# A change to a kernel

A Trainium2 kernel in raw Bass. Each change is traced through the code before it is run; then its result is given, and at the end why.

## The inputs

From the reference program:

~~~python
D_MODEL = 2048
BATCH = 1
SEQ = 256
DEPTH = 1
MOBA_HEADS = 8
MOBA_HEAD_DIM = 128
MOBA_WIDTH = MOBA_HEADS * MOBA_HEAD_DIM
MOBA_BLOCK = 256
MOBA_TOPK = 3
MOBA_Q_CHUNK = 64
PARTIAL_ROPE_DIM = MOBA_HEAD_DIM // 4
MLA_HEADS = 8
MLA_NOPE_DIM = 128
MLA_ROPE_DIM = 64
MLA_V_DIM = 128
MLA_Q_RANK = 512
MLA_KV_RANK = 256
MLA_WIDTH = MLA_HEADS * MLA_V_DIM
MLA_Q_BLOCK = 128
ROPE_THETA = 500000.0
D_FF = -(-8 * D_MODEL // (3 * 256)) * 256
EPS = 1e-6
N_BRANCHES = 2
IN_SIZES = (MOBA_WIDTH, MOBA_WIDTH, MOBA_WIDTH, MLA_Q_RANK, MLA_KV_RANK, MLA_ROPE_DIM, N_BRANCHES * D_MODEL)
IN_COLS = sum(IN_SIZES)
GLA_HEADS = 4
GLA_DK = 128
GLA_DV = 256
GLA_RANK = 16
GLA_TAU = 16.0
GLA_CHUNK = 64
DIFF_HEADS = 4
DIFF_DQK = 128
DIFF_DV = 2 * DIFF_DQK
Q_BLOCK = 128
D_FF_2 = 5632
CONV_W = 3
GLA_QK = GLA_HEADS * GLA_DK
GLA_V = GLA_HEADS * GLA_DV
DIFF_QK = DIFF_HEADS * 2 * DIFF_DQK
DIFF_V = DIFF_HEADS * DIFF_DV
MIX_WIDTH = GLA_V + DIFF_V
IN_COLS_2 = sum(IN_SPLITS)
def setup_inputs(seed=0):
    out = dict(first_inputs(seed))
    for name, value in second_inputs(seed + 1).items():
        if name != "x":
            out[name + "_2"] = value
    return out
def setup_inputs(seed=0):
    import zlib
    import numpy as np
    out = dict(_drawn_inputs(seed))
    spreads = {}
    factors = {'attn_norm': 5.311,
     'q_norm': 8.0,
     'kv_norm': 8.0,
     'b_alpha_2': 2.754,
     'lambda_q1_2': 8.0,
     'conv_b_2': 4.983,
     'ffn_norm': 8.0}
    for name, (base, spread) in spreads.items():
        noise = np.random.default_rng([zlib.crc32(name.encode()), seed]).standard_normal(out[name].shape)
        drawn = base * np.exp(spread * noise) if base else spread * noise
        out[name] = __import__('jax').numpy.asarray(drawn.astype(out[name].dtype))
    for name, factor in factors.items():
        out[name] = (out[name] * factor).astype(out[name].dtype)
    return out
~~~

## The kernel

This version passes the check below. Parts that the changes do not touch are left out, as marked.

~~~python
from contextlib import ExitStack
import numpy as np
import concourse.bass as bass
from concourse import mybir
F32 = mybir.dt.float32
F32R = mybir.dt.float32r
I32 = mybir.dt.int32
ALU = mybir.AluOpType
ACT = mybir.ActivationFunctionType
AX = mybir.AxisListType
ds = bass.ds
P = 128
TT = 2
T = P * TT
W = 512
CK = 2
RING = 4
# ... lines 18 to 22 left out
KD = D // P
DT = D // W
DFF = 5632
KF = DFF // P
# ... lines 27 to 32 left out
QKV = 3 * MH * MD
# ... lines 34 to 57 left out
V_ATT, V_Q, V_KV, V_FFN, V_FIN, V_PRE2, V_PRE3, V_BAL, V_GLA, V_DIF, V_ROWS = 0, 16, 20, 22, 38, 54, 70, 86, 90, 92, 94
V_CW, V_CB = 94, 94 + 3 * KF
V_ALL = V_CB + KF
# ... lines 61 to 73 left out
        self.c0, self.g0, self.t0, self.par = c0, g0, t0, t0 % 2
# ... lines 75 to 92 left out
class Count:
    def __init__(self, start, i=0, per=0):
        self.start, self.i, self.per = start, i, per
    def at(self, k):
        if self.per == 0 or (isinstance(self.i, int) and self.i == 0):
            return self.start + k
        return self.i * self.per + (self.start + k)
    def low(self, k):
        return self.start + k + (self.per * self.i if isinstance(self.i, int) else self.per)
class Chain:
    def __init__(self, eng, sem):
        self.eng, self.sem, self.base, self.k = eng, sem, 0, 0
        self.i, self.i0, self.per = 0, 0, 0
    def loop(self, i, i0, per):
        self.base, self.k = self.base + self.k, 0
        self.i, self.i0, self.per = i, i0, per
    def end(self, turns):
        assert self.k == self.per, f"the body's chain has {self.k} steps, not {self.per}"
        self.base, self.k, self.per = self.base + turns * self.per, 0, 0
# ... lines 112 to 130 left out
def landed(n, c):
    return Count(16 * ((n.start + c) // RING + 1), n.i, 16 * n.per // RING).at(0)
def rows_of(w):
    return w.rearrange("l (k p) n -> p (l k) n", p=P)
def two_blocks(nc, a, out):
    ctx = ExitStack()
    with ctx:
# ... lines 138 to 140 left out
        def sem(name):
            return ctx.enter_context(nc.semaphore(name))
        def at(name, word, shape, dt=F32):
            return nc.alloc_sbuf_tensor_at(name, [P] + shape, dt, offset=base + 4 * word)
        xa = [at("xa_hi", A0, [KD, T], F32R), at("xa_lo", A0 + 4096, [KD, T], F32R)]
# ... lines 146 to 171 left out
        qkv = at("qkv", E0 + 8192, [TT, QKV])
# ... lines 173 to 182 left out
        raw = at("raw", R0, [RING, CK, W])
        raw_ga, hi_ga, lo_ga = (at(f"{x}_ga", R0 + w0, [RING, KD, GR * 4], dt)
                                for x, w0, dt in (("raw", 0, F32), ("hi", 4096, F32R), ("lo", 8192, F32R)))
        hi = at("hi", R0 + 4096, [RING, CK, W], F32R)
        lo = at("lo", R0 + 8192, [RING, CK, W], F32R)
# ... lines 188 to 197 left out
        ident = at("ident", m, [P]); m += P
        vec = at("vec", m, [V_ALL]); m += V_ALL + (-V_ALL) % 8
# ... lines 200 to 258 left out
        misf = [x[:, :, :].rearrange("p a b -> p (a b)") for x in mis]
        accf = [x[:, :, :].rearrange("p a b -> p (a b)") for x in acc]
        raw_in = [sem(f"raw_in{j}") for j in range(RING)]
        hi_ready = sem("hi_ready")
        lo_ready = sem("lo_ready")
# ... lines 264 to 272 left out
        t1_ok, t2_ok, t3_ok, t4_ok = sem("t1_ok"), sem("t2_ok"), sem("t3_ok"), sem("t4_ok")
        t_hi, t_lo, t_used = sem("t_hi"), sem("t_lo"), sem("t_used")
        xf_sum, xf_hi, xf_lo = sem("xf_sum"), sem("xf_hi"), sem("xf_lo")
        p1_out, v_ok, x_ok, u_ok, y_ok = sem("p1_out"), sem("v_ok"), sem("x_ok"), sem("u_ok"), sem("y_ok")
        tile_sum, gate_ok, ff_out = sem("tile_sum"), sem("gate_ok"), sem("ff_out")
# ... lines 278 to 284 stand in the diff
        table_ok = sem("table_ok")
        att_in = sem("att_in")
        att_turned = sem("att_turned")
        rows_in = sem("rows_in")
        tab_in = sem("tab_in")
# ... lines 290 to 354 left out
        PH = {}
        order = [
            ("qkv", 6, KD, 0), ("gate0", 4, KD, 0), ("cq", 1, KD, 1), ("ckv", 1, KD, 1),
# ... lines 358 to 363 left out
        for name, tiles, k, items in order:
            PH[name] = (n_chunk, n_tile, n_item, k // CK)
            n_chunk += tiles * k // CK + (name == "ffn2")
            n_tile += tiles if name != "ga" else 0
            n_item += items
        SQ = dict(x=2, c=3, h=7, f=11, x2=13, m0=17, m1=18, x3=20, g0=23, g1=24)
        X_AT = {1: (1,), 2: (2,), 3: (3,), 4: (4, 5), 5: (6, 7)}
        X3_AT = {5: (4, 5), 6: (6, 7)}
        def half_bank(h):
            return misf[h // 2 % 2][:, h % 2 * W:(h % 2 + 1) * W]
        runs, c, g = [[], []], 0, 0
        for run, stages_of in enumerate((("out", "ffn", "down"), ("ffn2", "down2"))):
            tile0 = PH[stages_of[0]][1]
            for stage in stages_of:
                first = F_FIRST if stage == "ffn2" else 0
                for i in range(first, dict(out=DT // 2, ffn=FT, ffn2=FT, down=DT // 2, down2=DT // 2)[stage]):
# ... lines 380 to 421 left out
        def gains(row, n=4):
            return [vec[:, row + q:row + q + 1] for q in range(n)]
# ... lines 424 to 431 left out
        def _(sp):
            def x_half(h):
                t, j = X_HALVES[h]
                sp.dma_start(xin[:, t, j * W:(j + 1) * W], a["x"][0][t * P:(t + 1) * P, j * W:(j + 1) * W])\
                    .then_inc(x_in[h], 16)
            def load(n, c, src):
                slot = (n.start + c) % RING
                if n.low(c) >= RING:
                    sp.wait_ge(lo_ready, n.at(c - RING + 1))
                w = src.shape[2]
                sp.dma_start(raw[:, slot, :, 0:w], src).then_inc(raw_in[slot], 16)
            def tile(n, c0, w, col, k, width=W):
                for c in range(k // CK):
                    load(n, c0 + c, w[:, CK * c:CK * c + CK, ds(col, width)])
            def plain(phase, w, col, k, n_pairs):
                n0 = PH[phase][0]
                per = 2 * k // CK
                for i in pairs(sp, n_pairs):
                    n = Count(n0, i, per)
                    if phase == "in2a":
                        for c in range(RING, k // CK):
                            load(n, c, w[:, CK * c:CK * c + CK, ds(col, W)])
                    elif phase == "qkv" and isinstance(i, int):
# ... lines 455 to 460 stand in the diff
                    tile(n, k // CK, w, (col + W) + i * (2 * W), k)
            def couple(phase, w1, w2, col1, col2, k, n_pairs):
                n0 = PH[phase][0]
                per = 2 * k // CK
                for i in pairs(sp, n_pairs):
# ... lines 466 to 468 left out
            plain("qkv", w_in, 0, KD, 3)
# ... lines 470 to 478 left out
            def pair_chunks(p):
                for k in range(p.nk):
                    for h in range(2):
                        c = p.chunk(k, h)
                        slot = f_slot[c]
                        if f_prev[c] is not None:
                            sp.wait_ge(f_used, f_prev[c] + 1)
                        else:
                            sp.wait_ge(lo_ready if slot < 2 else chunk_used, old_use(p, c))
                        w, col = {"out": (w_out, (2 * p.i + h) * W), "ffn": ((w_gate, w_up)[h], p.i * W), "down": (w_down, (2 * p.i + h) * W),
                                  "ffn2": (w_f2, h * DFF + p.i * W), "down2": (w_fo2, (2 * p.i + h) * W)}[p.stage]
                        sp.dma_start(wf_raw[:, slot, 1, :, :], w[:, CK * k:CK * k + CK, col:col + W])\
# ... lines 491 to 493 left out
            for c in range(RING):
                slot = (PH["in2a"][0] + c) % RING
                sp.wait_ge(f_used, last_in(slot // 2))
                sp.dma_start(raw[:, slot, :, :], w_in2[:, CK * c:CK * c + CK, 0:W]).then_inc(raw_in[slot], 16)
            plain("in2a", w_in2, 0, KD, 1)
            slot = PH["ga"][0] % RING
            sp.wait_ge(lo_ready, PH["ga"][0] - RING + 1)
            sp.dma_start(raw_ga[:, slot, :, 0:GR], w_in2[:, :, C2["ga"]:C2["ga"] + GR]).then_inc(raw_in[slot], 16)
            for j, col in enumerate(BESIDE):
                tile(Count(PH["in2b"][0]), j * PH["in2b"][3], w_in2, col, KD)
            for i in pairs(sp, DT // 2):
                n = Count(PH["o2"][0], i, 2 * KD // CK)
                for j in range(2):
                    col = j * W + i * (2 * W)
                    for c in range(KD // CK):
                        row = O2_ROWS[c // 2] + c % 2 * CK
                        load(n, j * KD // CK + c, w_o2[:, row:row + CK, ds(col, W)])
# ... lines 511 to 514 left out
            for t in range(TT):
                for j in range(DT):
                    sp.wait_ge(fin_ok, DT * t + j + 1)
                    sp.dma_start(out[0, t * P:(t + 1) * P, j * W:(j + 1) * W],
                                 finals[j][:, t, :]).then_inc(out_done, 16)
            sp.wait_ge(out_done, 16 * DT * TT)
        @block.tensor
        def _(pe):
            def turn(item, src, pair, blocks=4, wait=True):
                if wait:
                    pe.wait_ge(staged, stages(item))
                for kb in range(blocks):
                    for t in range(TT):
                        last = nc.tensor.transpose(mis[pair][:, kb, t * P:(t + 1) * P],
                                                   src[:, t, kb * P:(kb + 1) * P], ident[:, :])
                last.then_inc(turned, 1)
            def tile(n, c0, k, x, tile_no, par, width=W, k0=0, sides=None, hook=None, beside=None):
                for c in range(k // CK):
# ... lines 533 to 541 left out
                    pe.wait_ge(lo_ready, n.at(c0 + c + 1))
# ... lines 543 to 553 left out
            def by_token(n, c0, k, x, tile_no, par, first, halves=None, side_of=None, hook=None, half_done=None):
# ... lines 555 to 567 left out
                def chunk(c, ts, used):
                    if c == 0 and 0 in ts and tile_no.low(0) >= 2:
                        pe.wait_ge(acc_free[par], tile_no.at(0))
                    if 0 in ts:
                        pe.wait_ge(lo_ready, n.at(c0 + c + 1))
# ... lines 573 to 593 left out
            def plain(phase, k, x, n_pairs, sides=None, item=None):
                n0, t0, _, per = PH[phase]
# ... lines 596 to 603 left out
            def couple(phase, k, xs, n_pairs, hooks, sides=None, k0=(0, 0)):
                n0, t0, _, per = PH[phase]
# ... lines 606 to 611 left out
            def attention_steps(g, first, head0, b, q, k, v, rope, diff, values_in=None):
                n = due(g, first, PERIOD, 0, GH)
                if n is not None:
                    if head0 + 2 * (n - 1) > 0 and n != 1:
                        pe.wait_ge(y_done, head0 + 2 * max(n - 1, 0))
                    for s in range(2):
                        for x, src in enumerate((q, k)):
                            for t in range(TT):
                                last = nc.tensor.transpose(misf[s][:, x * T + t * P:x * T + (t + 1) * P],
                                                           src(n, s, t), ident[:, :])
# ... lines 622 to 655 left out
                if n is not None:
                    for s in range(1 if diff else 2):
                        pe.wait_ge(head_probs, head0 + 2 * n + (2 if diff else s + 1))
                        for x in range(3):
                            last = nc.tensor.transpose(misf[s][:, W + x * P:W + (x + 1) * P],
                                                       b["p"][s][:, x * P:(x + 1) * P], ident[:, :])
                        last.then_inc(probs_turned, 2 if diff else 1)
            def moba_steps(g):
                if g == MOBA_FIRST:
                    pe.wait_ge(roped, 1)
                attention_steps(g, MOBA_FIRST, 0, ab,
                                lambda n, s, t: qkv[:, t, (2 * n + s) * MD:(2 * n + s + 1) * MD],
                                lambda n, s, t: qkv[:, t, (MH + 2 * n + s) * MD:(MH + 2 * n + s + 1) * MD],
                                lambda n, s, t: qkv[:, t, (2 * MH + 2 * n + s) * MD:(2 * MH + 2 * n + s + 1) * MD],
# ... lines 670 to 679 left out
                                True, False)
            pe.wait_ge(ident_ok, 2)
            def x_item(h):
                t, j = X_HALVES[h]
                if h >= 4:
                    pe.wait_ge(x_side, h - 3)
                pe.wait_ge(x_in[h], 16)
                for kb in range(4):
                    last = nc.tensor.transpose(half_bank(h)[:, kb * P:(kb + 1) * P],
                                               xin[:, t, j * W + kb * P:j * W + (kb + 1) * P], ident[:, :])
                last.then_inc(x_turned, 1)
            def gain_vectors():
                pe.wait_ge(rows_in, 16 * 13)
                pe.wait_ge(x_side, 5)
                for j, r in enumerate((V_ROWS, 2 * KF, 2 * KF)):
                    last = nc.tensor.transpose(misf[0][:, j * P:j * P + r], rows[0:r, j, :], ident[0:r, 0:r])
                last.then_inc(rows_turned, 1)
            for _ in range(WARM):
                nc.tensor.transpose(misf[1][:, 0:P], ident[:, :], ident[:, :])
            pe.wait_ge(att_in, 16)
            nc.tensor.transpose(accf[1][:, 0:KD], rows[0:KD, 0, :], ident[0:KD, 0:KD]).then_inc(att_turned, 1)
            x_item(0)
            for _ in range(WARM):
                nc.tensor.transpose(accf[1][:, W:W + P], ident[:, :], ident[:, :])
            n0, t0, _, per = PH["qkv"]
            def head_products(c, kk, t):
                kb, slot = c * CK + kk, (n0 + c) % RING
                xh, xl = (xa[j][:, kb, t * P:(t + 1) * P] for j in range(2))
                o = acc[t0 % 2][:, t, :]
                nc.tensor.matmul(o, xh, hi[:, slot, kk, :], start=kb == 0, stop=False)
# ... lines 710 to 718 stand in the diff
                    if c == 0 and t == 0:
                        continue
                    for h in {(0, 1): (2,), (1, 0): (3,), (2, 0): (4,), (2, 1): (5,),
                              (3, 0): (6,), (3, 1): (7,)}.get((c, t), ()):
# ... lines 723 to 725 left out
                    pe.wait_ge(lo_ready, n0 + c + 1)
                    if c % 2 == 0:
                        pe.wait_ge(x_side, c + t + 1)
                    for kk in range(CK):
                        last = head_products(c, kk, t)
                last.then_inc(chunk_used, 1)
            pe.wait_ge(vec_ok, 1)
            tile(Count(n0), per, KD, xa, tiles_of(t0 + 1), (t0 + 1) % 2)
            with pe.Fori(1, 3) as i:
                for j in range(2):
                    tile(Count(n0, i, 2 * per), j * per, KD, xa, tiles_of(t0 + j, i, 2), (t0 + j) % 2)
            n0, t0, _, per = PH["gate0"]
            for j in range(4):
                tile(Count(n0), j * per, KD, xa, tiles_of(t0 + j), (t0 + j) % 2,
                     beside=lambda c, j=j: moba_steps(j * per + c))
            n0, t0, i0, per = PH["cq"]
            tile(Count(n0), 0, KD, xa, tiles_of(t0), t0 % 2, beside=lambda c: moba_steps(4 * per + c))
            n0, t0, _, per = PH["ckv"]
            tile(Count(n0), 0, KD, xa, tiles_of(t0), t0 % 2, width=W_CKV,
                 hook={4: lambda: turn(i0, stg, 0)})
            n0, t0, _, per = PH["uq"]
# ... lines 747 to 752 left out
            n0, t0, _, per = PH["ukv"]
# ... lines 754 to 756 left out
            def mla_rope():
# ... lines 758 to 760 left out
                for hp in range(MH // 2):
                    for t in range(TT):
                        nc.tensor.transpose(mis[0][:, hp, t * P:(t + 1) * P],
                                            qr[:, t, hp * P:(hp + 1) * P], ident[:, :])
                for s in range(2):
                    for t in range(TT):
                        last = nc.tensor.transpose(mis[1][:, s, t * P:(t + 1) * P], krz[:, t, s, :], ident[:, :])
                last.then_inc(krt_turned, 1)
            n0, t0, _, per = PH["gate1"]
            for j in range(4):
# ... lines 771 to 776 left out
                tile(Count(n0), j * per, KD, xa, tiles_of(t0 + j), (t0 + j) % 2, beside=beside)
            i0 = PH["branch"][2]
            n0, t0, _, per = PH["branch"]
            for i in pairs(pe, DT):
                n = Count(n0, i, 2 * per)
                if isinstance(i, int):
# ... lines 783 to 787 left out
                tile(n, per, 8, xb, tiles_of(t0 + 1, i, 2), (t0 + 1) % 2, k0=8,
                     hook=None if isinstance(i, int) else {0: lambda: turn(i + (i0 - 1), stg, 0)})
# ... lines 790 to 917 left out
            n0, t0, _, per = PH["in2a"]
# ... lines 919 to 924 left out
            pe.wait_ge(lo_ready, n1 + 1)
# ... lines 926 to 937 left out
            n0, t0, _, per = PH["in2b"]
# ... lines 939 to 1016 left out
            n0, t0, _, per = PH["o2"]
# ... lines 1018 to 1043 left out
            n0, t0, _, per = PH["ffn2"]
# ... lines 1045 to 1049 left out
            for p in run_c:
                begun = set()
                for k in range(p.nk):
# ... lines 1053 to 1064 left out
                    if p is e1 and k >= p.nk - 3:
                        continue
# ... lines 1067 to 1071 left out
            for t in range(TT):
                for k, h in sorted(last_three, key=lambda kh: kh[::-1]) if t else last_three:
# ... lines 1074 to 1076 left out
                    for kk in range(CK):
                        w2 = [wf[:, f_slot[c], j, kk, :] for j in range(2)]
                        last = product(results_of(e1)[h][t], operand(e1, 2 * k + kk, t), *w2, False,
                                       k == e1.nk - 1 and kk == 1)
# ... lines 1081 to 1083 left out
        def _(act):
            chain = Chain(act, act_chain)
            act.dma_start(rows[V_ATT:V_ATT + KD, 0, :], a["attn_norm"].rearrange("l (k p) -> (l k) p", p=P))\
                .then_inc(att_in, 16)
            def split(n, c, width=W):
                slot = (n.start + c) % RING
                act.wait_ge(raw_in[slot], landed(n, c))
                if n.low(c) >= RING:
                    act.wait_ge(chunk_used, n.at(c - RING + 1))
                nc.scalar.activation(hi[:, slot, :, 0:width], raw[:, slot, :, 0:width], ACT.Copy)\
                    .then_inc(hi_ready, 1)
# ... lines 1095 to 1097 left out
            def side_hi(item, dst, kb, gain=None, pair=0, blocks=4):
                act.wait_ge(turned, item + 1)
                if gain is None:
                    for half in range(2):
                        last = nc.scalar.activation(dst[0][:, ds(kb + 2 * half, 2), :],
                                                    mis[pair][:, 2 * half:2 * half + 2, :], ACT.Copy)
                else:
                    for j in range(blocks):
                        last = nc.scalar.activation(dst[0][:, ds(kb + j, 1), :], mis[pair][:, j:j + 1, :],
                                                    ACT.Copy, scale=gain[j])
# ... lines 1108 to 1110 left out
            def ev(dst, par, scale, width=W):
                nc.scalar.activation(dst, acc[par][:, 0, 0:width], ACT.Copy, scale=scale)\
# ... lines 1113 to 1115 left out
            def half_hi(h, halves, dst, turned_ok, hi_ok, row):
                t, j = halves[h]
                act.wait_ge(turned_ok, h + 1)
                for q in range(4):
                    last = nc.scalar.activation(dst[0][:, 4 * j + q, t * P:(t + 1) * P],
                                                half_bank(h)[:, q * P:(q + 1) * P], ACT.Copy,
                                                scale=vec[:, row + 4 * j + q:row + 4 * j + q + 1])
                last.then_inc(hi_ok, 1)
            def x_hi(h):
# ... lines 1125 to 1133 stand in the diff
                    for c in range(per):
                        if isinstance(i, int) and j == 0:
                            for h in X_AT.get(c, ()):
                                x_hi(h)
                            if c >= 6:
                                t = c - 6
                                square(xin[:, t, :], junk[:, t, :], ss_x[:, t:t + 1]).then_inc(squares, 1)
# ... lines 1141 to 1146 stand in the diff
                            last.then_inc(cs_ok, 1)
                        if c == LEAD and (j == 1 or not isinstance(i, int)):
# ... lines 1149 to 1159 stand in the diff
                n = due(g, first, PERIOD, 2, GH)
                if n is not None:
                    for s in range(2):
                        act.wait_ge(head_turned, head0 + 2 * n + s + 1)
                        if n:
                            act.wait_ge(head_scores, head0 + 2 * n + s - 1)
                        nc.scalar.activation(b["qk"][s][:, :, :].rearrange("p a b -> p (a b)"),
                                             misf[s][:, 0:W], ACT.Copy).then_inc(head_qk, 1)
# ... lines 1168 to 1177 left out
                if n is not None:
                    for s in range(1 if diff else 2):
# ... lines 1180 to 1182 left out
                        nc.scalar.activation(b["pt"][s][:, :], misf[s][:, W:W + 384], ACT.Copy)\
# ... lines 1184 to 1189 left out
            def head_out(n, s, head0=MH):
                nc.scalar.activation(xb[0][:, head0 + 2 * n + s, :], misf[s][:, 0:T], ACT.Copy).then_inc(y_hi, 1)
            def moba_out(n, s):
                head_out(n, s, 0)
            def sigmoid(par, col):
                for t in range(TT):
                    nc.scalar.activation(gates[:, t, col:col + W], acc[par][:, t, :], ACT.Sigmoid,
                                         scale=rs_x[:, t:t + 1]).then_inc(acc_free[par], 1)
            n0, t0, _, per = PH["gate0"]
            n = Count(n0)
            for c in range(5 * per):
                if c == LEAD:
                    results(n, -1)
                    ev(qkv[:, 0, 5 * W:], (t0 - 1) % 2, rs_x[:, 0:1])
# ... lines 1204 to 1220 left out
            for c in range(6):
                if c == LEAD:
# ... lines 1223 to 1227 left out
                    nc.scalar.activation(kr[:, :, :], stg[:, :, KVR:W_CKV], ACT.Copy).then_inc(squares, 1)
# ... lines 1229 to 1247 left out
            n0, t0, _, per = PH["gate1"]
            n = Count(n0)
            for c in range(4 * per):
# ... lines 1251 to 1258 left out
                if c == MLA_FIRST:
                    act.wait_ge(krt_turned, 1)
                    nc.scalar.activation(qrt[:, :, :], mis[0][:, :, :], ACT.Copy)
                    nc.scalar.activation(krt[:, :, :], mis[1][:, 0:2, :], ACT.Copy).then_inc(krt_in, 1)
# ... lines 1263 to 1279 left out
            def x_form_hi(stage, q):
                act.wait_ge(xf_sum, forms_due(stage, q))
                x, raw_x = x_place(stage, q)
                nc.scalar.activation(x[:, 0, :, :], raw_x[:, 1, :, :], ACT.Copy).then_inc(xf_hi, 1)
# ... lines 1284 to 1300 left out
            def t_hi_of(p, k):
                tt, tr = t_set(p, k)
                act.wait_ge(t4_ok, p.set(k) + 1)
                nc.scalar.activation(tt[:, 0, :, :], tr[:, 1, :, :], ACT.Copy).then_inc(t_hi, 1)
# ... lines 1305 to 1316 left out
            def ff_split_hi(m, run=0):
# ... lines 1318 to 1321 left out
                for q, k in enumerate(D_RUNS[run]):
                    if k // 2 == m:
                        dst, src = (ef4, ef4_raw) if run else (ef, ef_raw)
                        nc.scalar.activation(dst[:, q, 0, :, :], src[:, q, 1, :, :], ACT.Copy).then_inc(ef_hi, 1)
            def p1_copy(p):
# ... lines 1327 to 1339 left out
                nc.scalar.activation(sums_of(p)[0][:, 0, :], misf[0][:, 0:W], ACT.Copy).then_inc(p1_out, 1)
# ... lines 1341 to 1460 left out
            n0, t0, _, per = PH["in2a"]
# ... lines 1462 to 1487 left out
            act.wait_ge(raw_in[n1 % RING], landed(Count(n1), 0))
            act.wait_ge(chunk_used, n1 - RING + 1)
            nc.scalar.activation(hi_ga[:, n1 % RING, :, 0:GR], raw_ga[:, n1 % RING, :, 0:GR], ACT.Copy)\
                .then_inc(hi_ready, 1)
            n0, t0, i4, per = PH["in2b"]
            def gla_steps(g):
# ... lines 1494 to 1512 left out
                for half in range(2):
                    h = due(g, GLA_FIRST, GLA_PERIOD, 5 + half, GH)
                    if h is not None:
# ... lines 1516 to 1518 left out
                        nc.scalar.activation(gx, gx, ACT.Exp, scale=-1.0 / 16.0).then_inc(gl_exp, 1)
# ... lines 1520 to 1523 left out
            def silu(par, col):
                for t in range(TT):
                    nc.scalar.activation(sig[:, t, col:col + W], acc[par][:, t, :], ACT.Silu,
                                         scale=rs_in2[:, t:t + 1]).then_inc(acc_free[par], 1)
            for j in range(NB):
                for c in range(per):
                    if c == LEAD:
                        results(Count(n0), j * per - 1)
                        if j == 0:
                            ev(proj2[:, 0, W:2 * W], (t0 - 1) % 2, rs_in2[:, 0:1])
                            act.wait_ge(scales_turned, 1)
                            nc.scalar.activation(gat[0:GR, :], misf[1][0:GR, W:W + T], ACT.Copy).then_inc(scales_in, 1)
# ... lines 1536 to 1606 left out
            for c in range(2 * per):
# ... lines 1608 to 1616 left out
                if c == per + LEAD:
                    results(n, per - 1)
                    for t in range(TT):
                        nc.scalar.activation(stg[:, t, :], acc[t0 % 2][:, t, :], ACT.Copy,
                                             scale=rs_x3[:, t:t + 1]).then_inc(acc_free[t0 % 2], 1)
# ... lines 1622 to 1638 left out
            def tap(m):
                act.wait_ge(a_in, m + 1)
                for q in range(4):
                    kb = 4 * m + q
                    last = nc.scalar.activation(ff_raw[:, kb, :], a_sb[:, q, :], ACT.Identity,
                                                bias=vec[:, V_CB + kb:V_CB + kb + 1],
                                                scale=vec[:, V_CW + 2 * KF + kb:V_CW + 2 * KF + kb + 1])
# ... lines 1646 to 1726 left out
            nc.scalar.activation(rs_tmp[:, 0:1], ident[:, 0:1], ACT.Sqrt)
# ... lines 1728 to 1735 left out
        def _(dve):
            chain = Chain(dve, dve_chain)
            V = nc.vector
            def split(n, c, width=W):
                slot = (n.start + c) % RING
                dve.wait_ge(hi_ready, n.at(c + 1))
                V.tensor_tensor(lo[:, slot, :, 0:width], raw[:, slot, :, 0:width],
                                hi[:, slot, :, 0:width].bitcast(F32), ALU.subtract).then_inc(lo_ready, 1)
# ... lines 1744 to 1754 left out
            def side_lo(item, dst, kb, gain=None, pair=0, blocks=4):
                dve.wait_ge(hi_side, item + 1)
                if gain is None:
                    for half in range(2):
                        last = V.tensor_tensor(dst[1][:, ds(kb + 2 * half, 2), :],
                                               mis[pair][:, 2 * half:2 * half + 2, :],
                                               dst[0][:, ds(kb + 2 * half, 2), :].bitcast(F32), ALU.subtract)
                else:
                    for j in range(blocks):
                        last = V.scalar_tensor_tensor(dst[1][:, ds(kb + j, 1), :], mis[pair][:, j:j + 1, :], gain[j],
                                                      dst[0][:, ds(kb + j, 1), :].bitcast(F32), ALU.mult, ALU.subtract)
# ... lines 1766 to 1768 left out
            def ev(dst, par, scale, width=W):
                V.tensor_scalar(dst, acc[par][:, 1, 0:width], scale, None, ALU.mult).then_inc(acc_free[par], 1)
            def angles():
                dve.wait_ge(tab_in, 48)
                chain.step(V.tensor_copy(posf[:, :], posi[:, :]))
                for t in range(TT):
                    chain.mark(V.tensor_scalar(ang[:, t, :], invf[:, :], posf[:, t:t + 1], None, ALU.mult))
                chain.join()
                chain.mark(V.tensor_scalar(trn[:, 0, :, :], ang[:, :, :], 1.0 / (2 * np.pi), 0.25, ALU.mult, ALU.add))
                chain.step(V.tensor_scalar(trn[:, 1, :, :], ang[:, :, :], 1.0 / (2 * np.pi), None, ALU.mult))
                chain.step(V.tensor_scalar(rnd[:, :, :, :], trn[:, :, :, :], MAGIC, None, ALU.add))
                chain.step(V.tensor_scalar(rnd[:, :, :, :], rnd[:, :, :, :], MAGIC, None, ALU.subtract))
                for k, part in enumerate(TWO_PI):
                    for f in range(2):
                        chain.mark(V.scalar_tensor_tensor(trn[:, f, :, :], rnd[:, f, :, :], -part,
                                                          ang[:, :, :] if k == 0 else trn[:, f, :, :],
                                                               ALU.mult, ALU.add))
                    chain.join()
                chain.step(V.tensor_scalar(trn[:, 0, :, :], trn[:, 0, :, :], float(np.pi / 2), None, ALU.add))
                V.tensor_scalar(trn[:, :, :, :], trn[:, :, :, :], 3.1415925, -3.1415925, ALU.min, ALU.max)\
                    .then_inc(ang_ok, 1)
            def gain_vectors():
                dve.wait_ge(rows_turned, 1)
                V.tensor_copy(vec[:, KD:V_ROWS], misf[0][:, KD:V_ROWS])
                V.tensor_copy(vec[:, V_CW:V_CW + 2 * KF], misf[0][:, P:P + 2 * KF])
                V.tensor_copy(vec[:, V_CW + 2 * KF:V_ALL], misf[0][:, 2 * P:2 * P + 2 * KF]).then_inc(vec_ok, 1)
                dve.wait_ge(vec_ok, 2)
                V.tensor_tensor(gfin[:, :], vec[:, V_FIN:V_FIN + KD], vec[:, V_PRE2:V_PRE2 + KD], ALU.mult)\
                    .then_inc(vec_ok, 1)
            def half_lo(h, halves, dst, hi_ok, side_ok, row):
                t, j = halves[h]
                dve.wait_ge(hi_ok, h + 1)
                for q in range(4):
                    last = V.scalar_tensor_tensor(dst[1][:, 4 * j + q, t * P:(t + 1) * P],
                                                  half_bank(h)[:, q * P:(q + 1) * P],
                                                  vec[:, row + 4 * j + q:row + 4 * j + q + 1],
                                                  dst[0][:, 4 * j + q, t * P:(t + 1) * P].bitcast(F32),
                                                  ALU.mult, ALU.subtract)
                last.then_inc(side_ok, 1)
            def x_lo(h):
# ... lines 1809 to 1817 stand in the diff
                    for c in range(per):
# ... lines 1819 to 1826 stand in the diff
                        if c == LEAD and (j == 1 or not isinstance(i, int)):
# ... lines 1828 to 1839 stand in the diff
                x1, x2 = x[:, :, 0:half], x[:, :, half:2 * half]
                co, si = (cs[:, t, f, ::step].unsqueeze(1).to_broadcast([P, heads, half]) for f in range(2))
                b = [r[:, 0:heads * half].rearrange("p (h f) -> p h f", h=heads) for r in rope_t]
                chain.mark(V.tensor_tensor(b[0], x1, co, ALU.mult))
                chain.mark(V.tensor_tensor(b[1], x2, si, ALU.mult))
                chain.mark(V.tensor_tensor(b[2], x2, co, ALU.mult))
                chain.step(V.tensor_tensor(b[3], x1, si, ALU.mult))
                chain.mark(V.tensor_tensor(x1, b[0], b[1], ALU.subtract))
                chain.step(V.tensor_tensor(x2, b[2], b[3], ALU.add))
            def attention_steps(g, first, head0, b, scale, bias, out, diff):
# ... lines 1850 to 1855 left out
                if n is not None:
                    for s in range(2):
# ... lines 1858 to 1861 left out
                        chain.step(V.scalar_tensor_tensor(p[:, :], misf[s][:, W:W + 384], scale, bias[:, :],
# ... lines 1863 to 1885 left out
            def moba_out(n, s):
                V.tensor_tensor(xb[1][:, 2 * n + s, :], misf[s][:, 0:T], xb[0][:, 2 * n + s, :].bitcast(F32),
                                ALU.subtract).then_inc(y_done, 1)
            n0, t0, _, per = PH["gate0"]
            n = Count(n0)
            for c in range(5 * per):
                if c == LEAD:
                    results(n, -1)
                    ev(qkv[:, 1, 5 * W:], (t0 - 1) % 2, rs_x[:, 1:2])
# ... lines 1895 to 1897 left out
                    for t in range(TT):
                        rotate(qkv[:, t, 0:2 * MH * MD].rearrange("p (h f) -> p h f", f=MD)[:, :, 0:MROPE], t,
# ... lines 1900 to 1946 left out
            n0, t0, _, per = PH["gate1"]
# ... lines 1948 to 1989 left out
            def x_forms(stage, q):
# ... lines 1991 to 2002 left out
                V.tensor_tensor(out[FG], a12, out[FF_], ALU.subtract).then_inc(xf_sum, 1)
# ... lines 2004 to 2028 left out
            def f_lo_of(p, k, h):
                c = p.chunk(k, h)
                dve.wait_ge(f_hi, c + 1)
                V.tensor_tensor(wf[:, f_slot[c], 1, :, :], wf_raw[:, f_slot[c], 1, :, :],
                                wf[:, f_slot[c], 0, :, :].bitcast(F32), ALU.subtract).then_inc(f_lo, 1)
# ... lines 2034 to 2045 left out
            def middle(p):
                du, us = sums_of(p)
                dve.wait_ge(p1_out, p.no + 1)
                V.tensor_tensor(us[:, 0, :], misf[1][:, W:2 * W], du[:, 0, :], ALU.subtract).then_inc(v_ok, 1)
# ... lines 2050 to 2056 left out
            def finish(p):
# ... lines 2058 to 2066 left out
                V.tensor_tensor(out[:, 1, :], acc[p.par][:, 1, :], du[:, 1, :], ALU.subtract).then_inc(tile_sum, 1)
# ... lines 2068 to 2089 left out
            def ff_forms(m, run=0):
                for q, k in enumerate(D_RUNS[run]):
                    if k // 2 == m:
# ... lines 2093 to 2102 left out
                        V.tensor_tensor(g, a12, f, ALU.subtract).then_inc(ef_sum, 1)
            def ff_split_lo(m, run=0):
                dve.wait_ge(hi_side, (i2, PH["ffn2"][2])[run] + m + 1)
                V.tensor_tensor(ff_lo[:, 4 * m:4 * m + 4, :], ff_raw[:, 4 * m:4 * m + 4, :],
                                ff_hi[:, 4 * m:4 * m + 4, :].bitcast(F32), ALU.subtract).then_inc(side, 1)
                for q, k in enumerate(D_RUNS[run]):
                    if k // 2 == m:
                        dve.wait_ge(ef_hi, len(D_S) * run + q + 1)
                        dst, src = (ef4, ef4_raw) if run else (ef, ef_raw)
                        V.tensor_tensor(dst[:, q, 1, :, :], src[:, q, 1, :, :], dst[:, q, 0, :, :].bitcast(F32),
                                        ALU.subtract).then_inc(ef_lo, 1)
# ... lines 2114 to 2259 left out
            n0, t0, _, per = PH["in2a"]
# ... lines 2261 to 2296 left out
            dve.wait_ge(hi_ready, n1 + 1)
            V.tensor_tensor(lo_ga[:, n1 % RING, :, 0:GR], raw_ga[:, n1 % RING, :, 0:GR],
                            hi_ga[:, n1 % RING, :, 0:GR].bitcast(F32), ALU.subtract).then_inc(lo_ready, 1)
# ... lines 2300 to 2529 left out
            V.engine_nop().then_inc(raw_in[F_OLD2 % RING], 16)
            V.engine_nop().then_inc(hi_ready, 1)
            V.engine_nop().then_inc(lo_ready, 1)
# ... lines 2533 to 2627 left out
            def part_sum(t, h):
# ... lines 2629 to 2631 left out
                V.tensor_tensor(dst[:, t, :], acc[par][:, t, :], dst[:, t, :],
                                ALU.subtract if t == 1 and h == 0 else ALU.add).then_inc(down2_sum, 1)
# ... lines 2634 to 2667 left out
        def _(pool):
# ... lines 2669 to 2673 left out
            G_.memset(ident[:, :], 0.0).then_inc(ident_ok, 1)
            pool.wait_ge(ident_ok, 1)
            select(ident[:, :], [[-1, P]], 0, 1, ALU.not_equal, 1.0).then_inc(ident_ok, 1)
# ... lines 2677 to 2770 left out
~~~

## The check

Each version is built for the chip and then run in the instruction-level simulator with its race detector on. The run must end, and the outputs must be finite and agree with the reference within bounds. A version can fail by a data race, a semaphore race, a deadlock, NaN or inf, wrong values, a read of memory that it has not written, or a refusal by the build. The simulator fills memory that was never written with NaN and refuses most reads of bytes that still belong to an earlier tile.

## Change 1, to the kernel above

~~~diff
--- before.py
+++ after.py
@@ -278,7 +278,8 @@
         ef_sum, ef_hi, ef_lo = sem("ef_sum"), sem("ef_hi"), sem("ef_lo")
         a_turned, b_turned, a_in, b_in = sem("a_turned"), sem("b_turned"), sem("a_in"), sem("b_in")
         x_turned, x_hi_ok, x_side = sem("x_turned"), sem("x_hi_ok"), sem("x_side")
-        c0_hi, c0_lo = sem("c0_hi"), sem("c0_lo")
+        c0_in, c0_hi, c0_lo = sem("c0_in"), sem("c0_hi"), sem("c0_lo")
+        x0_hi, x0_lo = sem("x0_hi"), sem("x0_lo")
         x3_staged, x3_turned = sem("x3_staged"), sem("x3_turned")
         x3_hi_ok, x3_side = sem("x3_hi_ok"), sem("x3_side")
         o2_half, down2_part, down2_sum = sem("o2_half"), sem("down2_part"), sem("down2_sum")
@@ -455,6 +456,11 @@
                         for c in range(k // CK):
                             for h in ((0,), (1,), (), (2, 3), (4, 5), (6, 7), (), ())[c]:
                                 x_half(h)
+                            if c == 0:
+                                sp.dma_start(raw[:, n0 % RING, 0:1, :], w[:, 0:1, ds(col, W)]).then_inc(c0_in, 16)
+                                sp.dma_start(raw[:, n0 % RING, 1:2, :], w[:, 1:2, ds(col, W)])\
+                                    .then_inc(raw_in[n0 % RING], 16)
+                                continue
                             load(n, c, w[:, CK * c:CK * c + CK, ds(col, W)])
                     else:
                         tile(n, 0, w, col + i * (2 * W), k)
@@ -710,9 +716,11 @@
                 nc.tensor.matmul(o, xh, lo[:, slot, kk, :], start=False, stop=False)
                 return nc.tensor.matmul(o, xl, hi[:, slot, kk, :], start=False, stop=kb == KD - 1)
             pe.wait_ge(c0_lo, 1)
+            pe.wait_ge(x0_lo, 1)
             head_products(0, 0, 0)
             x_item(1)
             pe.wait_ge(lo_ready, n0 + 1)
+            pe.wait_ge(x0_lo, 2)
             head_products(0, 1, 0)
             for c in range(per):
                 for t in range(TT):
@@ -1125,9 +1133,20 @@
                 half_hi(h, X_HALVES, xa, x_turned, x_hi_ok, V_ATT)
             act.wait_ge(ident_ok, 2)
             nc.scalar.activation(rs_tmp[:, 0:1], ident[:, 0:1], ACT.Copy)
+            n0, t0, _, per = PH["qkv"]
+            def x0_hi_block(q):
+                return nc.scalar.activation(xa[0][:, q, 0:P], half_bank(0)[:, q * P:(q + 1) * P], ACT.Copy,
+                                            scale=vec[:, V_ATT + q:V_ATT + q + 1])
+            act.wait_ge(c0_in, 16)
+            nc.scalar.activation(hi[:, n0 % RING, 0, :], raw[:, n0 % RING, 0, :], ACT.Copy).then_inc(c0_hi, 1)
             act.wait_ge(vec_ok, 1)
-            x_hi(0)
-            n0, t0, _, per = PH["qkv"]
+            act.wait_ge(x_turned, 1)
+            x0_hi_block(0).then_inc(x0_hi, 1)
+            x0_hi_block(1).then_inc(x0_hi, 1)
+            act.wait_ge(raw_in[n0 % RING], landed(Count(n0), 0))
+            nc.scalar.activation(hi[:, n0 % RING, 1, :], raw[:, n0 % RING, 1, :], ACT.Copy).then_inc(hi_ready, 1)
+            x0_hi_block(2).then_inc(x0_hi, 1)
+            x0_hi_block(3).then_inc(x_hi_ok, 1)
             for i in pairs(act, 3):
                 n = Count(n0, i, 2 * per)
                 for j in range(2):
@@ -1141,6 +1160,7 @@
                         if isinstance(i, int) and j == 1 and c == 2:
                             root(0, rs_x)
                             act.wait_ge(rstd_ok, 1)
+                        if isinstance(i, int) and j == 1 and c == 6:
                             act.wait_ge(ang_ok, 1)
                             for t in range(TT):
                                 last = nc.scalar.activation(cs[:, t, :, :], trn[:, :, t, :], ACT.Sin)
@@ -1149,11 +1169,6 @@
                             results(n, j * per - 1)
                             ev(qkv[:, 0, ds(i * (2 * W) + (j - 1) * W, W)], (t0 + j - 1) % 2, rs_x[:, 0:1])
                         if isinstance(i, int) and j == 0 and c == 0:
-                            act.wait_ge(raw_in[n0 % RING], landed(n, 0))
-                            nc.scalar.activation(hi[:, n0 % RING, 0, :], raw[:, n0 % RING, 0, :], ACT.Copy)\
-                                .then_inc(c0_hi, 1)
-                            nc.scalar.activation(hi[:, n0 % RING, 1, :], raw[:, n0 % RING, 1, :], ACT.Copy)\
-                                .then_inc(hi_ready, 1)
                             continue
                         split(n, j * per + c)
             def attention_steps(g, first, head0, b, out, diff):
@@ -1809,9 +1824,27 @@
                 half_lo(h, X_HALVES, xa, x_hi_ok, x_side, V_ATT)
             dve.wait_ge(att_turned, 1)
             V.tensor_copy(vec[:, V_ATT:V_ATT + KD], accf[1][:, 0:KD]).then_inc(vec_ok, 1)
+            n0, t0, _, per = PH["qkv"]
+            def c0_lo_part(kk):
+                return V.tensor_tensor(lo[:, n0 % RING, kk, :], raw[:, n0 % RING, kk, :],
+                                       hi[:, n0 % RING, kk, :].bitcast(F32), ALU.subtract)
+            def x0_lo_block(q):
+                return V.scalar_tensor_tensor(xa[1][:, q, 0:P], half_bank(0)[:, q * P:(q + 1) * P],
+                                              vec[:, V_ATT + q:V_ATT + q + 1], xa[0][:, q, 0:P].bitcast(F32),
+                                              ALU.mult, ALU.subtract)
+            dve.wait_ge(c0_hi, 1)
+            c0_lo_part(0).then_inc(c0_lo, 1)
             dve.wait_ge(vec_ok, 1)
-            x_lo(0)
-            n0, t0, _, per = PH["qkv"]
+            dve.wait_ge(x0_hi, 1)
+            x0_lo_block(0).then_inc(x0_lo, 1)
+            dve.wait_ge(x0_hi, 2)
+            x0_lo_block(1).then_inc(x0_lo, 1)
+            dve.wait_ge(hi_ready, n0 + 1)
+            c0_lo_part(1).then_inc(lo_ready, 1)
+            dve.wait_ge(x0_hi, 3)
+            x0_lo_block(2).then_inc(x0_lo, 1)
+            dve.wait_ge(x_hi_ok, 1)
+            x0_lo_block(3).then_inc(x_side, 1)
             for i in pairs(dve, 3):
                 n = Count(n0, i, 2 * per)
                 for j in range(2):
@@ -1819,8 +1852,8 @@
                         if isinstance(i, int) and j == 0:
                             for h in X_AT.get(c, ()):
                                 x_lo(h)
-                            if c == 7:
-                                angles()
+                        if isinstance(i, int) and j == 1 and c == 5:
+                            angles()
                         if isinstance(i, int) and j == 1 and c == 2:
                             norm(0, ss_x, rs_x, D, SQ["x"])
                             gain_vectors()
@@ -1828,12 +1861,6 @@
                             results(n, j * per - 1)
                             ev(qkv[:, 1, ds(i * (2 * W) + (j - 1) * W, W)], (t0 + j - 1) % 2, rs_x[:, 1:2])
                         if isinstance(i, int) and j == 0 and c == 0:
-                            dve.wait_ge(c0_hi, 1)
-                            V.tensor_tensor(lo[:, n0 % RING, 0, :], raw[:, n0 % RING, 0, :],
-                                            hi[:, n0 % RING, 0, :].bitcast(F32), ALU.subtract).then_inc(c0_lo, 1)
-                            dve.wait_ge(hi_ready, n0 + 1)
-                            V.tensor_tensor(lo[:, n0 % RING, 1, :], raw[:, n0 % RING, 1, :],
-                                            hi[:, n0 % RING, 1, :].bitcast(F32), ALU.subtract).then_inc(lo_ready, 1)
                             continue
                         split(n, j * per + c)
             def rotate(x, t, heads, half, step):
~~~

### Trace

1. Hunks in order.
- Semaphores: adds `c0_in`, `x0_hi`, `x0_lo`.
- SP: chunk 0 of `qkv` becomes two DMAs into `raw[:, n0 % RING, 0:1]` (`c0_in`) and `1:2` (`raw_in[n0 % RING]`).
- PE: adds waits `x0_lo` 1 and 2 around the first `head_products`.
- ACT head: `x_hi(0)` is replaced by four block copies from `half_bank(0)`, with the chunk 0 `hi` copies interleaved.
- ACT: the wait on `ang_ok` and the Sin move from c == 2 to c == 6 of j == 1. The old chunk 0 body is removed.
- DVE head: `x_lo(0)` is replaced by four blocks, with the chunk 0 `lo` parts interleaved. `angles()` moves from j 0, c 7 to j 1, c 5. The old chunk 0 body is removed.

2. SP. `qkv` is first in `order`, so the walk takes n0 = 0 and slot 0. The two DMAs have different semaphores, so neither can complete the other's count: `c0_in` reaches 16 for row 0, and `raw_in[0]` reaches 16 for row 1. `landed(Count(0), 0)` is 16*(0//4+1) = 16. The `continue` skips `load` for c = 0 only, so the slot 0 reload at c = 4 makes `raw_in[0]` 32, as before. That reload waits `lo_ready` >= 4-4+1 = 1, which `c0_lo_part(1).then_inc(lo_ready, 1)` supplies. The earlier reader `c0_lo_part(0)` sits before it on the in-order DVE, and both ACT reads come before the `hi_ready` that DVE waited for. The slot reuse is covered.

3. Do ACT and DVE deadlock? ACT waits `c0_in`, copies row 0 and increments `c0_hi`. It then waits `vec_ok` 1, which comes from DVE's `tensor_copy` before any new DVE wait. It waits `x_turned` 1, which PE increments in `x_item(0)` before its new waits. DVE after `vec_ok` waits `c0_hi` 1, then `x0_hi` 1, 2, `hi_ready` 1, `x0_hi` 3, `x_hi_ok` 1. ACT posts blocks 0 and 1 (`x0_hi` 1, 2), then `hi_ready`, then block 2 (`x0_hi` 3), then block 3 (`x_hi_ok` 1). The order matches and no edge runs back. PE's `c0_lo` and `x0_lo` both come from DVE. No cycle.

4. PE operands. `head_products(0, 0, 0)` reads `xa[0]` and `xa[1]` block 0 for t = 0, plus `hi` and `lo` row 0. `x0_lo` >= 1 follows DVE's block 0, which followed ACT's block 0, and `c0_lo` covers row 0. `head_products(0, 1, 0)` needs block 1 and row 1: `x0_lo` >= 2 and `lo_ready` >= 1. Blocks 2 and 3 for t = 0 are first read at c = 1, t = 0. PE has by then executed c = 0, t = 1 with `x_side` >= 0+1+1 = 2. The first increment of `x_side` is `x0_lo_block(3)`, after block 2 on the same queue; the second is `x_lo(1)`. So these are written before use.

5. Counts of `x_hi_ok` and `x_side`. Each gets one increment for half 0, and `X_AT` starts at half 1, so `half_lo` for h = 1 waits `x_hi_ok` 2 correctly. `x0_lo` ends at 3 and is never waited for above 2. Each new semaphore has one incrementing queue.

6. Removed and moved work. The old wait for `landed(n, 0)` reappears in the ACT head; the old waits `c0_hi` 1 and `hi_ready` 1 reappear in the DVE head. `angles()` now precedes DVE's `split` of j 1, chunk 5, and ACT waits `ang_ok` at c == 6, after its own split 5. DVE needs only ACT's split 4 to arrive there, so the move does not close a cycle. The chain keeps its own counts in DVE program order. The allocations of `trn`, `ang` and `rnd` are left out; no conflict can be read from printed lines.

7. PSUM, on PE's side. With `misf` of 4*256 = 1024 fp32, each tensor is two 2 KiB banks. `half_bank(0)` is `misf[0][:, 0:512]`, one whole bank; `half_bank(1)` is the second. `x_item(1)` writes the second bank while ACT and DVE read the first, so PE does not meet them. The matmuls write `acc[t0 % 2]`, with kb 0 carrying `start` for its bank; x_item(1) does not touch that bank.

8. PSUM, between ACT and DVE. Does anything keep the two readers of `half_bank(0)` apart? Before the change, `half_hi` read all four blocks, and only `last.then_inc(hi_ok, 1)` released `half_lo`: one engine at a time in that bank. Now ACT issues

`x0_hi_block(0).then_inc(x0_hi, 1)`
`x0_hi_block(1).then_inc(x0_hi, 1)`

back to back, and DVE runs `dve.wait_ge(x0_hi, 1)` then `x0_lo_block(0)`. At `x0_hi` = 1, ACT begins block 1, columns 128:256 of the bank, while DVE begins block 0, columns 0:128 of the same bank, on all 128 partitions. ACT waits for no DVE semaphore between its blocks 0 and 1.

The Trainium skill's PSUM page says that any two of the engines in one bank and quadrant at once raise `PSUM_COLLISION`, that ScalarE-read with VectorE-read is included, and that disjoint columns of the bank do not help. Reads against reads are therefore no escape.

9. The other pairs. After block 1, ACT copies `hi` row 1 in SBUF, then reads block 2; DVE's `x0_lo_block(1)` needs `x0_hi` 2 only. Nothing orders ACT block 2 after DVE block 1. ACT then goes from block 2 straight to block 3, while DVE reads block 2 at `x0_hi` 3: again one bank and no edge. Only DVE block 3, behind `x_hi_ok`, has the bank free of ACT; ACT's next half uses `half_bank(1)`. So three pairs are unordered, the first by construction nearly simultaneous. Could the earlier `c0_lo_part(0)` delay DVE enough? It only shifts DVE; that is timing and not an edge.

10. Operand legality. `x0_lo_block` takes one PSUM tensor and one SBUF tensor with a `[P, 1]` scalar; outputs go to SBUF. All start at partition 0. That is legal.

11. Weighing. Data values are all produced before use, the counts agree, and there is no cycle. The defect is bank sharing: ACT's block q+1 against DVE's block q in `half_bank(0)`, with no wait from DVE to ACT. The remaining doubt is whether the detector reports two reads in one bank at disjoint columns. If it does not, the version should pass, since the values themselves are well ordered. The forecast is an unordered PSUM bank access at the first pair.

Verdict before the run: it fails with a data race (chance of passing: 45 in 100).

### Result

The version failed with a data race.

~~~text
PsumBankConflict: PSUM bank conflict (core 0): DVE READ(mis0) and the earlier Activation READ(mis0) both use PSUM bank 4, partitions 0-31, and nothing orders them: the earlier instruction is Activation instruction #8 and engine DVE is only synchronized with Activation instructions through #4.
Prior Instruction I-14120 : ACT Activation out=[dt.float32r@xa_hi_49_set+768:[[4096, 128], [1, 128]]] in=[dt.float32@mis0_set+384:[[1024, 128], [1, 128]], 0, dt.float32@vec_106_set+3:[[270, 128], [1, 1]], 0] func=ActivationFunctionType.Copy  update:S[x_hi_ok]++1
Current Instruction I-17577 : DVE TensorScalarPtr wait:S[x0_hi]>=1 out=[dt.float32r@xa_lo_50_set:[[4096, 128], [1, 128]]] in=[dt.float32@mis0_set:[[1024, 128], [1, 128]], dt.float32@vec_106_set:[[270, 128], [1, 1]], dt.float32@xa_hi_49_set:[[4096, 128], [1, 128]]] op0=AluOpType.mult reverse0=False op1=AluOpType.subtract reverse1=False apply_transpose=False is_tensor_scalar_addr=False is_scalar_tensor_tensor=True is_tensor_tensor_scan=False negate_second_output=False  update:S[x0_lo]++1
~~~

## Trying a fix

Steps 8 and 9 found this fault. The DVE read is `x0_lo_block(0)` behind `x0_hi` 1 (Activation #4); Activation #8, offset 384, is `x0_hi_block(3)`, further along the same unordered run. Each ACT block after the first needs a wait on the preceding `x0_lo`.

~~~diff
--- before.py
+++ after.py
@@ -1143,8 +1143,11 @@
             act.wait_ge(x_turned, 1)
             x0_hi_block(0).then_inc(x0_hi, 1)
+            act.wait_ge(x0_lo, 1)
             x0_hi_block(1).then_inc(x0_hi, 1)
             act.wait_ge(raw_in[n0 % RING], landed(Count(n0), 0))
             nc.scalar.activation(hi[:, n0 % RING, 1, :], raw[:, n0 % RING, 1, :], ACT.Copy).then_inc(hi_ready, 1)
+            act.wait_ge(x0_lo, 2)
             x0_hi_block(2).then_inc(x0_hi, 1)
+            act.wait_ge(x0_lo, 3)
             x0_hi_block(3).then_inc(x_hi_ok, 1)
             for i in pairs(act, 3):
~~~

The two engines now alternate in `half_bank(0)`: each ACT block follows the preceding DVE block, and each DVE block follows its own ACT block. `hi_ready` is posted before ACT waits for `x0_lo` 2, so no cycle forms. `x0_lo` still ends at 3 with one incrementing queue. The main risk is a second fault hidden so far, likely in the moved `angles()`, whose buffers lie in left-out lines. Chance of passing: 80 in 100.

The patched version passed the check.

The run confirms that the three waits on `x0_lo` cure the fault; the patched version was not run on a chip. No wait is spare: each orders the next Activation read after a DVE read. The patch gives up the overlap between the engines' reads of `half_bank(0)`. The forecast credits `hi_ready` for the absence of a cycle, but DVE raises `x0_lo` to 2 before it waits for `hi_ready`. The feared second fault did not appear.

## Why change 1 failed

The deciding rule is in the Trainium skill's PSUM page: two engines in one bank and quadrant must be ordered, reads against reads and disjoint columns included. The older code was protected because `half_hi` signals only on `last.then_inc(hi_ok, 1)`.

By that page, reads that overlap in time on a chip raise `PSUM_COLLISION`, and the readers mostly get wrong data. The failed version was not run on a chip.

The trace in hindsight. Step 8 decided it, from `x0_hi_block(0).then_inc(x0_hi, 1)` and the read-against-read rule.

Step 9 is false in "So three pairs are unordered": DVE block 0 is unordered with Activation blocks 1, 2 and 3, block 1 with 2 and 3, and block 2 with 3, so six pairs. The reported pair, DVE 0 with Activation 3, is not among the three it named. Step 11 repeats the short list in "ACT's block q+1 against DVE's block q", and its forecast "at the first pair" missed the pair that was reported.

Step 6 is too narrow in "DVE needs only ACT's split 4": before `angles()` DVE also passes `gain_vectors()`, which waits `rows_turned`, and `angles()` itself waits `tab_in`. The patched version keeps that move and passes, so the step's conclusion, that no cycle closes, stands.

Step 11's doubt is settled: the checker does report two reads at disjoint columns. Step 2's n0 = 0 rested on a left-out start value; step 6's allocations were left out.

To carry over. When a PSUM read shared by ScalarE and VectorE is split into blocks with a semaphore per block, check whether the first engine's later blocks still read the bank and quadrant that the second has just been released into; disjoint columns and reads on both sides give no protection.
